# A change to a kernel

A Trainium2 kernel in raw Bass. Each change is traced through the code before it is run; then its result is given, and at the end why.

## The inputs

From the reference program:

~~~python
D_MODEL = 1024
BATCH = 1
SEQ = 1024
DEPTH = 1
D_PLE = 256
D_MIX = D_MODEL
ATTN_HEADS = 8
HEAD_DIM = 64
D_ATTN = ATTN_HEADS * HEAD_DIM
POOL_WINDOWS = (2, 4, 8, 16)
POOL_GROUPS = len(POOL_WINDOWS)
D_POOL = D_MIX - D_ATTN
POOL_CH = D_POOL // POOL_GROUPS
D_IN = 3 * D_ATTN + ATTN_HEADS + D_POOL
D_FF = int(math.ceil(8 * D_MODEL / 3 / 256) * 256)
Q_BLOCK = 128
RMS_EPS = 1e-6
DEPTH_2 = 2
CHUNK = 64
MEM_LEN = 256
MEM_HEADS = 4
MEM_W = MEM_HEADS * HEAD_DIM
MIX_W = D_MODEL
BR_W = MIX_W - MEM_W
A_HEADS = BR_W // HEAD_DIM
B_HEADS = BR_W // (2 * HEAD_DIM)
LORA_W = 64
LORA_A = 64
N_A = DEPTH_2 // 2
N_B = DEPTH_2 - N_A
A_SHIFT = 3 * BR_W + LORA_W + LORA_A
A_IN = A_SHIFT + BR_W + 2 * MEM_W
B_IN = 2 * BR_W + 2 * MEM_W
NORM_EPS = 1e-6
LNX_EPS = 64e-5
_drawn_inputs = setup_inputs
def setup_inputs(seed=0):
    out = dict(first_inputs(seed))
    for name, value in second_inputs(seed + 1).items():
        if name != "x":
            out[name + "_2"] = value
    return out
def setup_inputs(seed=0):
    import zlib
    import numpy as np
    out = dict(_drawn_inputs(seed))
    spreads = {}
    factors = {'mem_norm_2': 8.0,
     'a_w2_2': 8.398,
     'a_lnx_b_2': 13.529,
     'b_lam_k1_2': 4.654,
     'b_subln_2': 15.966,
     'a_a0_2': 6.11,
     'a_k_k_2': 6.032,
     'a_k_a_2': 4.831,
     'a_lnx_w_2': 4.992,
     'kv_norm_2': 3.589}
    for name, (base, spread) in spreads.items():
        noise = np.random.default_rng([zlib.crc32(name.encode()), seed]).standard_normal(out[name].shape)
        drawn = base * np.exp(spread * noise) if base else spread * noise
        out[name] = __import__('jax').numpy.asarray(drawn.astype(out[name].dtype))
    for name, factor in factors.items():
        out[name] = (out[name] * factor).astype(out[name].dtype)
    return out
~~~

## The kernel

This version passes the check below. Parts that the changes do not touch are left out, as marked.

~~~python
import math
from contextlib import ExitStack, contextmanager
import numpy as np
import concourse.bass as bass
import concourse.mybir as mybir
F32 = mybir.dt.float32
F32R = mybir.dt.float32r
ALU = mybir.AluOpType
ACT = mybir.ActivationFunctionType
AX = mybir.AxisListType
ds = bass.ds
P = 128
D = 1024
S = 1024
KT = D // P
ST = S // P
HALF = 512
EPS = 1e-6
NEG = -1.0e30
HD = 64
ATT_H = 8
ATT_W = ATT_H * HD
# ... lines 23 to 27 left out
MEM_W = 256
BR = 768
BT = BR // P
LORA = 64
# ... lines 32 to 39 left out
class Chip:
# ... lines 41 to 43 left out
        self.engines = {"pe": self.pe, "act": self.act, "dve": self.dve, "pool": self.pool}
# ... lines 45 to 52 left out
    def new_sem(self, name, engine=None):
# ... lines 54 to 61 left out
    def mark(self, name, instruction, by=1, label=None):
# ... lines 63 to 72 left out
    def on_act(self, ins, label=None):
        return self.mark("act", ins, label=label)
    def on_dve(self, ins, label=None):
        return self.mark("dve", ins, label=label)
    def on_pool(self, ins, label=None):
        return self.mark("pool", ins, label=label)
# ... lines 79 to 81 left out
    def wait(self, engine, *ticks):
        for t in ticks:
            if t is None:
                continue
            e = self.names[id(engine)]
            if t.loop is not None and t.loop is self.loop:
                self._wait_in_loop(engine, t.sem, t.k, t.base)
                continue
            value = t.base if t.loop is None else t.base + t.loop["per"][t.sem] * (t.loop["n"] - 1) + t.k
            if self.seen.get((e, t.sem, None), 0) < value:
                self.seen[e, t.sem, None] = value
                engine.wait_ge(self.sems[t.sem], value)
# ... lines 94 to 107 left out
    def settle(self, engine):
        if self.loop and self.fresh.pop(self.names[id(engine)], False):
            engine.sem_inc(self.idle, 1)
    @contextmanager
    def fori(self, n):
# ... lines 113 to 123 left out
        for name, ticks in self.events.items():
            if any(t.loop is self.loop for t in ticks):
                self.known["event", self.n_loops, name] = [(t.sem, t.k) for t in ticks if t.loop is self.loop]
        self.loop = None
    def post(self, name, *ticks):
        self.events[name] = ticks
    def need(self, engine, *names):
        for name in names:
            ticks = self.events.get(name, ())
            self.wait(engine, *ticks)
            if self.loop and not any(t.loop is self.loop for t in ticks):
                for sem, k in self.known.get(("event", self.loop["id"], name), ()):
                    per = self.known.get(("per", self.loop["id"], sem), 4096)
                    self._wait_in_loop(engine, sem, k - per, self.loop["base"].get(sem, 0))
# ... lines 138 to 140 left out
    def now(self, name):
        assert self.loop is None
        return Tick(name, None, self.count[name], 0)
    def join(self, *engines):
        for e in engines or self.engines.values():
            self.wait(e, *(self.now(n) for n in self.engines))
# ... lines 147 to 149 left out
    def at(self, col, *shape):
        n = math.prod(shape)
        if (col, n) not in self.pieces:
            self.pieces[col, n] = self.nc.alloc_sbuf_tensor_at(f"r{col}_{n}", [P, n], F32R, offset=self.base + 4 * col)
        ap = self.pieces[col, n][:, :]
        return ap if len(shape) == 1 else ap.rearrange("p (a b) -> p a b", a=shape[0])
# ... lines 156 to 158 left out
    def at(self, col, *shape):
        n = math.prod(shape)
        ap = self.tile[:, col:col + n]
        if len(shape) == 1:
            return ap
        names = "abcd"[:len(shape)]
        sizes = {names[j]: shape[j] for j in range(1, len(shape))}
        return ap.rearrange(f"p ({' '.join(names)}) -> p {' '.join(names)}", **sizes)
# ... lines 167 to 177 left out
def build(nc, A, out, known, upto="all"):
# ... lines 179 to 188 left out
class Kernel:
    X = 0
    HN = 8192
    W = 16384
    WSLOT = FT * P // 2
    CONST = W + 4 * (FT * P // 2)
    BIG = CONST + 3328
    def __init__(self, c, ctx, A, out):
        self.c, self.A, self.out = c, A, out
# ... lines 198 to 200 left out
        self.sb = Mem(nc.alloc_sbuf_tensor_at("sb", [P, cols], F32, offset=base))
        self.sr = Rounded(nc, base)
        self.ps = ctx.enter_context(nc.psum_tensor("ps", [P, 8, HALF], F32))
        self.x = self.sb.at(self.X, KT, S)
        self.hn = self.sb.at(self.HN, KT, S)
# ... lines 206 to 209 left out
        self.scratch_x = nc.dram_tensor("xs", [P, KT, S], F32).ap()
        self.x_kept = self.x_back = None
        col = self.CONST
# ... lines 213 to 220 left out
        self.vec, at = {}, 0
# ... lines 222 to 224 left out
        self.eps, self.lnx_eps, self.stat = const(1), const(1), const(64)
        self.low = const(CH)
# ... lines 227 to 234 left out
    def constants(self):
        c, sb, A = self.c, self.sb, self.A
        I32 = mybir.dt.int32
        def step(ins):
            c.wait(c.pool, c.on_pool(ins))
# ... lines 240 to 267 left out
        c.wait(pool, c.now("pool"))
# ... lines 269 to 277 left out
        c.wait(dve, c.now("pool"))
# ... lines 279 to 281 left out
        c.wait(dve, c.now("dve"))
# ... lines 283 to 288 left out
        c.wait(dve, c.now("dve"))
        for j in range(6):
            c.on_dve(dve.tensor_copy(sf[j], si[j]))
        c.wait(dve, c.now("dve"))
# ... lines 293 to 295 left out
        c.wait(c.sp, c.now("pool"))
        at = 0
# ... lines 298 to 306 left out
        c.wait(c.pe, t, c.now("pool"))
        c.on_pe(c.pe.transpose(self.ps[:, 0, 0:P], rows[:, 0, :], self.ident))
        c.on_pe(c.pe.transpose(self.ps[:, 0, P:2 * P], rows[:, 1, :], self.ident))
        c.wait(dve, c.now("pe"))
        c.on_dve(dve.tensor_copy(self.vecs, self.ps[:, 0, 0:self.n_vec]))
        c.join()
    def load_rows(self, src, n_rows, n_cols, dst, at):
        c, kt = self.c, n_cols // P
        stage = [self.sb.at(at + j * n_cols, n_cols) for j in range(2)]
        c.wait(c.sp, *(c.now(n) for n in c.engines))
        with c.fori(n_rows // (2 * P)) as i:
            for j in range(2):
                c.wait_before(c.sp, f"turned{j}")
                t = c.load(self.io[j], stage[j], src[ds(i * 2 * P + j * P, P), :])
# ... lines 321 to 326 left out
                for b in range((kt + 3) // 4):
                    n = min(4, kt - 4 * b)
                    to = dst[:, 4 * b:4 * b + n, ds(i * 2 * P + j * P, P)]
                    fr = self.ps[:, 2 * j + b, 0:n * P].rearrange("p (a b) -> p a b", a=n)
                    if b == 0:
                        c.wait(c.dve, t)
                        c.on_dve(c.dve.tensor_copy(to, fr), label=f"copied{j}0")
                    else:
                        c.wait(c.act, t)
                        c.on_act(c.act.copy(to, fr), label=f"copied{j}1")
# ... lines 337 to 355 stand in the diff
        c.wait(c.act, t)
        src = self.ps[:, 0:(n + HALF - 1) // HALF, :].rearrange("p a b -> p (a b)")[:, 0:n]
        c.wait(c.act, c.on_act(c.act.activation(out, src, ACT.Ln, bias=eps, scale=1.0 / width)))
        return c.on_act(c.act.activation(out, out, ACT.Exp, scale=-0.5))
    def scale_tiles(self, dst, src, gain, rstd):
        c = self.c
# ... lines 362 to 394 stand in the diff
        self.x_kept = c.load(self.xio, self.scratch_x, self.x)
    def fetch_x(self):
# ... lines 397 to 412 stand in the diff
        at = self.W + 2 * j * self.HI
        raw, hi = self.sb.at(at, nk, P), self.sr.at(at + self.HI, nk, P).bitcast(F32)
        c.need(c.sp, f"wread{j}")
        if width < P:
            c.need(c.dve, f"wread{j}")
            c.wait(c.sp, c.on_dve(c.dve.memset(raw, 0.0)))
        t = c.load(self.wsem[j], raw[:, :, 0:width], w.rearrange("(k p) n -> p k n", p=P)[:, :, ds(column, width)])
        c.wait(c.act, t)
        th = c.on_act(c.act.copy(self.sr.at(at + self.HI, nk, P), raw))
# ... lines 422 to 429 stand in the diff
        return t
    def weight_tile(self, nk, i, j, x, evac, n_cols=S, width=P, banks=0):
        c = self.c
        at = self.W + 2 * j * self.HI
        lo, hi = self.sr.at(at, nk, P), self.sr.at(at + self.HI, nk, P)
        halves = (n_cols + HALF - 1) // HALF
        c.need(c.pe, f"wready{j}")
        for h in range(halves):
            m = min(HALF, n_cols - h * HALF)
# ... lines 439 to 467 stand in the diff
        c = self.c
        width = 2 * P
# ... lines 470 to 476 stand in the diff
            t = c.load(self.wsem[0], raw, wv[:, :, ds(i * width + col, width)])
            c.wait(c.act, t)
            c.wait(c.dve, t)
            parts = []
            for q in range(KT // 2):
                two = raw[:, 2 * q:2 * q + 2, :]
                t = c.on_act(c.act.copy(rh[q], two))
                c.wait(c.dve, t)
                parts.append(c.on_dve(c.dve.tensor_tensor(rl[q], two, rh[q].bitcast(F32), ALU.subtract)))
            for s in range(rows // P):
                bank = self.ps[:, s % 8, 0:width]
                c.need(c.pe, f"vbank{s}")
                for q in range(KT):
                    c.wait(c.pe, parts[q // 2])
                    for n, (a, b) in enumerate(((0, rh), (0, rl), (1, rh))):
# ... lines 492 to 494 left out
                c.post("vread", t)
                to = dst[:, s, ds(i * width, width)]
                e, on_e, cp = (c.dve, c.on_dve, c.dve.tensor_copy) if s % 2 else (c.act, c.on_act, c.act.copy)
                c.wait(e, t)
                c.settle(e)
                c.post(f"vbank{s}", on_e(cp(to, bank)))
        c.post("wread0", t)
        c.join()
    def to(self, dst):
        c = self.c
        def evac(i, j, h, bank, t):
            m = bank.shape[1]
            d = dst(i, j)[:, h * HALF:h * HALF + m]
            e, on_e, cp = (c.dve, c.on_dve, c.dve.tensor_copy) if h else (c.act, c.on_act, c.act.copy)
            c.wait(e, t)
# ... lines 510 to 515 stand in the diff
        sc = self.sb.at(at + 2 * S, 4, S)
        pt = self.sb.at(at + 6 * S, 2, HALF)
        on = self.sb.at(at + 7 * S, 2, P)
        c.on_dve(c.dve.memset(qz, 0.0))
        c.join()
        stat = lambda iq, h: self.stat[:, 4 * ((2 * iq + h) % 16):4 * ((2 * iq + h) % 16) + 4]
        with c.fori(n) as i:
# ... lines 523 to 525 left out
            for h in range(2):
                o = slice(64 * h, 64 * h + 64)
                staged = c.on_act(c.act.activation(qz[o, h, :], q(i)[o, :], ACT.Copy, scale=0.125))
            src, maxed, exped, normed, group = {}, {}, {}, {}, [0]
            def scores(iq):
                nk = nkeys(iq)
                for h in range(2):
# ... lines 533 to 535 left out
                    for b in range(0, nk, HALF):
                        m = min(HALF, nk - b)
                        t = c.pe.matmul(bank[:, b:b + m], qz[:, h, iq * P:(iq + 1) * P], k(i)[:, b:b + m], start=True, stop=True)
                    t = c.on_pe(t)
                    c.post("scored", t)
                    buf, s4 = sc[:, (2 * iq + h) % 4, 0:nk], stat(iq, h)
                    c.wait(c.dve, t)
                    if bias:
                        add, ready = bias(h, iq)
                        c.wait(c.dve, ready)
# ... lines 546 to 579 left out
            def values(iq):
# ... lines 581 to 583 left out
                pending = []
# ... lines 585 to 622 left out
            def turn_out(iq, scaled):
                ob = ps[:, 6 + iq % 2, :]
                c.wait(c.pe, scaled)
                t = c.on_pe(c.pe.transpose(ob[:, P:2 * P], on[:, iq % 2, :], self.ident))
                c.post(f"out{iq % 2}", t)
                c.wait(c.act, t)
                c.settle(c.act)
                c.post(f"obank{iq % 2}", c.on_act(c.act.copy(out(i, iq), ob[:, P:2 * P])))
# ... lines 631 to 633 left out
            for iq in range(ST):
                normalise(iq)
                if iq:
                    scaled = scale(iq - 1, multiplied)
                if iq + 1 < ST:
                    scores(iq + 1)
                if iq:
                    turn_out(iq - 1, scaled)
# ... lines 642 to 645 left out
        c.join()
    def block_one(self):
        self.mixer()
        self.feed_forward()
        self.embedding_gate()
# ... lines 651 to 668 stand in the diff
        fz, fa, fone = sb.at(at + 4160, S), sb.at(at + 5184, S), sb.at(at + 6208, S)
        bf = self.stat[0:ATT_H, 0:1]
        c.wait(c.sp, *(c.now(e) for e in c.engines))
        tb = c.load(self.misc, bf, A["b_forget"].rearrange("l h -> (l h)").rearrange("(h o) -> h o", o=1))
        c.wait(c.dve, tb)
        def forget(h, bank, t):
            c.wait(c.dve, t)
            return c.on_dve(c.dve.tensor_scalar(fz[0:ATT_H, h * HALF:(h + 1) * HALF], bank, bf, None, ALU.add))
        self.linear_once(w_in, KT, 3 * ATT_W, ATT_H, xs, forget)
        z, a, one = fz[0:ATT_H], fa[0:ATT_H], fone[0:ATT_H]
        c.on_dve(c.dve.memset(one, 1.0))
        c.wait(c.act, c.on_act(c.act.activation(a, z, ACT.Abs)))
        c.wait(c.act, c.on_act(c.act.activation(a, a, ACT.Exp, scale=-1.0)))
        t = c.on_act(c.act.activation(a, a, ACT.Ln, bias=self.ones[0:ATT_H, 0:1]))
        c.wait(c.dve, t)
        t = c.on_dve(c.dve.scalar_tensor_tensor(a, z, 0.0, a, ALU.min, ALU.subtract))
        c.wait(c.dve, t)
        t = c.on_dve(c.dve.tensor_tensor_scan(z, one, a, 0.0, ALU.mult, ALU.subtract))
        c.wait(c.sp, t)
        c.load(self.misc, self.scratch_c, z)
        mix = self.hn
# ... lines 690 to 692 left out
        tw = c.load(self.wsem[0], pw, A["w_pool"].rearrange("l g a b -> (l g a) b").rearrange("(g a) b -> a g b", a=P))
        c.join()
        free = None
        for g in range(POOL_G):
            win = 2 << g
            src = u[:, g, :]
            c.wait(c.pool, *(c.now(e) for e in ("dve", "pe")))
            c.wait(c.pool, c.on_pool(c.pool.iota(inv, [[1, S]], base=1, channel_multiplier=0,
# ... lines 701 to 722 left out
        c.post("wread0", c.now("pe"))
        cb, bb = sb.at(at + 7424 + 0, 2, S), sb.at(at + 7424 + 2 * S, 4, S)
        masked = c.pool.to_reg(NEG)
        def rows_of_pair(i):
            c.need(c.sp, "biased")
            self.tc = c.load(self.misc, cb, self.scratch_c[ds(2 * i, 2), :].partition_broadcast(P))
        def bias(h, iq):
# ... lines 730 to 732 left out
            c.settle(c.pool)
            t = c.on_pool(c.pool.affine_select(buf, cb[:, h, 0:(iq + 1) * P], [[-1, (iq + 1) * P]], ALU.is_ge, masked,
                                               base=iq * P, channel_multiplier=1))
            c.post("biased", t)
            return buf, t
        c.wait(c.sp, *(c.now(e) for e in ("pe", "act", "dve", "pool", "misc")))
        self.attention(
            4, lambda i: q[:, ds(i, 1), :].rearrange("p a b -> p (a b)"),
            lambda i: k[:, ds(i, 1), :].rearrange("p a b -> p (a b)"),
            lambda i, j: v[:, j, ds(i * P, P)],
            lambda i, iq: mix[:, ds(i, 1), iq * P:(iq + 1) * P].rearrange("p a b -> p (a b)"),
            at, lambda iq: (iq + 1) * P, bias=bias, per_pair=rows_of_pair)
        for t0, gain in ((0, "g_attn_grp"), (4, "g_pool_grp")):
            tiles = [mix[:, t0 + j, :] for j in range(4)]
            r = sb.at(B, S)
            self.rstd(tiles, S, ATT_W, self.eps, r, B + S)
# ... lines 749 to 770 stand in the diff
            t = c.load(self.wsem[2], raw, w_down[:, ds(2 * i, 2), :])
            c.wait(c.act, t)
            for q in range(2):
                hi = sr.at(down_hi + q * D, D)
                th = c.on_act(c.act.copy(hi, raw[:, q, :]))
                c.wait(c.dve, t, th)
                tl = c.on_dve(c.dve.tensor_tensor(sr.at(down + q * D, D), raw[:, q, :], hi.bitcast(F32), ALU.subtract))
            c.post("down_ready", th, tl)
        def down_part():
            wh, wl, gh, gl = ([sr.at(col + q * S, S) for q in range(2)] for col in (down_hi, down, g_hi, g_lo))
            c.need(c.pe, "down_ready", "g0", "g1")
            for o in range(KT):
                for h in range(2):
                    b = 4 + (2 * o + h) % 4
                    out, tok = slice(o * P, (o + 1) * P), slice(h * HALF, (h + 1) * HALF)
                    c.need(c.pe, f"dbank{b}")
                    t = c.on_pe(self.product(self.ps[:, b, :], lambda q: (wh[q][:, out], wl[q][:, out]),
                                             lambda q: (gh[q][:, tok], gl[q][:, tok]), 2))
                    c.wait(c.dve, t)
                    c.post(f"dbank{b}", c.on_dve(c.dve.tensor_tensor(y[:, o, tok], y[:, o, tok], self.ps[:, b, :], ALU.add)))
            c.post("down_read", t)
        def evac(n):
            gn = g[:, n, :]
            def of(i, j, h, bank, t):
                part = gn[:, h * HALF:(h + 1) * HALF]
                if j == 0:
                    c.need(c.act, f"g{n}")
                    c.wait(c.act, t)
                    self.silu[h] = c.on_act(c.act.activation(part, bank, ACT.Silu))
                    return self.silu[h]
                c.wait(c.dve, t, self.silu[h])
                free = t = c.on_dve(c.dve.tensor_tensor(part, part, bank, ALU.mult))
                if h == 1:
                    c.need(c.act, "down_read")
                    c.need(c.dve, "down_read")
                    c.wait(c.act, t)
                    hi = sr.at(g_hi + n * S, S)
                    th = c.on_act(c.act.copy(hi, gn))
                    c.wait(c.dve, th)
                    tl = c.on_dve(c.dve.tensor_tensor(sr.at(g_lo + n * S, S), gn, hi.bitcast(F32), ALU.subtract))
                    c.post(f"g{n}", th, tl)
                return free
            return of
        self.silu = {}
        def pair(i, first=False, last=False):
            for n in range(2):
                self.fetch(w[1], KT, (2 * i + n) * P, 1)
                self.weight_tile(KT, i, 0, xs, evac(n))
# ... lines 819 to 822 left out
                if not (n and last):
                    self.fetch(w[0], KT, (2 * i + n + 1) * P, 0)
                self.weight_tile(KT, i, 1, xs, evac(n))
        pair(0, first=True)
        with c.fori(FT // 2 - 2) as i:
            pair(i + 1)
        pair(FT // 2 - 1, last=True)
# ... lines 830 to 841 stand in the diff
        r = sb.at(B, S)
        tiles = [e[:, j, :] for j in range(KT)]
        self.rstd(tiles, S, D, self.eps, r, B + S)
        self.scale_tiles(tiles, tiles, self.vec["g_ple"], r)
# ... lines 846 to 851 stand in the diff
            c.wait(c.act, t)
            c.need(c.act, f"gated{j}{h}")
            t = free = c.on_act(c.act.activation(b, bank, ACT.Sigmoid))
            c.wait(c.dve, t)
            part = slice(h * HALF, (h + 1) * HALF)
            c.post(f"gated{j}{h}", c.on_dve(c.dve.tensor_tensor(
# ... lines 858 to 869 stand in the diff
        with c.fori(ST // 2) as i:
            for j in range(2):
                c.wait_before(c.pool, f"turned{j}")
                t = c.on_pool(c.pool.tensor_copy(st[:, j], self.x[:, :, ds(i * 2 * P + j * P, P)]))
# ... lines 874 to 882 left out
                ta = c.on_act(c.act.copy(row[:, j, 0:HALF], ps[:, 2 * j, :]), label=f"a{j}")
                tb = c.on_dve(c.dve.tensor_copy(row[:, j, HALF:D], ps[:, 2 * j + 1, :]), label=f"b{j}")
                c.wait(c.sp, ta, tb)
                c.load(self.io[j], o[ds(i * 2 * P + j * P, P), :], row[:, j, :], label=f"stored{j}")
        c.wait(c.sp, c.now("io0"), c.now("io1"))
# ... lines 888 to 891 left out
    def memory(self):
        c, sb = self.c, self.sb
        B = self.BIG
        self.mhat = sb.at(B + 25600, KT, MEM)
        self.load_rows(self.A["mem_2"].rearrange("b m d -> (b m) d"), MEM, D, self.mhat, B)
        r = sb.at(B, MEM)
        tiles = [self.mhat[:, j, :] for j in range(KT)]
        c.wait(c.dve, self.rstd(tiles, MEM, D, self.eps, r, B + MEM))
        for t in tiles:
            c.on_dve(c.dve.tensor_tensor(t, t, r, ALU.mult))
        c.join()
    def do(self, engine, deps, make):
        c = self.c
        c.wait(engine, *deps)
        return c.mark(c.names[id(engine)], make())
    def layer_a(self):
        c, sb, A, ps = self.c, self.sb, self.A, self.ps
        B = self.BIG
        w_in = A["a_w_in_2"].rearrange("l a b -> (l a) b")
        mix = sb.at(B, KT, S)
        rkv = sb.at(B, 3 * BT, S)
        lora = sb.at(B + 18432, S)
        rs12 = sb.at(B + 19456, S)
        w2, a2 = sb.at(B + 20480, BR), sb.at(B + 20480 + BR, BR)
        zt = [sb.at(B + 22016 + j * (S + 1), S + 1) for j in range(2)]
        dz = sb.at(B + 22016 + 2 * (S + 1), S)
# ... lines 918 to 923 stand in the diff
        c.on_dve(c.dve.memset(w2, 0.0))
        c.on_dve(c.dve.memset(a2, 0.0))
        c.wait(c.sp, c.now("dve"))
        tl = c.load(self.misc, w2[0:LORA, :], A["a_w2_2"].rearrange("l a b -> (l a) b"))
        tl = c.load(self.misc, a2[LORA:P, :], A["a_a2_2"].rearrange("l a b -> (l a) b"))
        c.join()
        def shifted(dst, j, col):
            t = self.do(c.dve, [self.copied[0], self.copied[1]],
                        lambda: c.dve.tensor_tensor(dz, zt[j][:, 0:S], zt[j][:, 1:S + 1], ALU.subtract))
            c.wait(c.dve, t)
            return c.dve.scalar_tensor_tensor(dst, dz, mu[:, col], zt[j][:, 1:S + 1], ALU.mult, ALU.add)
        self.copied = {}
        def evac(i, j, h, bank, t):
            e, on_e, cp = ((c.act, c.on_act, c.act.copy), (c.dve, c.on_dve, c.dve.tensor_copy))[h]
            c.wait(e, t)
            c.need(e, f"shifted{j}")
            free = self.copied[h] = on_e(cp(zt[j][:, 1 + h * HALF:1 + (h + 1) * HALF], bank))
            if h == 1:
                c.need(c.dve, f"shifted{1 - j}")
# ... lines 943 to 952 stand in the diff
        self.linear_once(w_in, KT, 3 * BR, P, xs, evac_lora)
        self.fetch_x()
        sq = [zt[0][:, 0:S], zt[1][:, 0:S]]
        read = [None, None]
        for p in range(BT):
            c.wait(c.act, read[p % 2])
            t = c.on_act(c.act.activation(sq[p % 2], rkv[:, BT + p, :], ACT.Square, scale=self.vec["a_k_k_2"][:, p:p + 1]))
            c.wait(c.pe, t)
            for h in range(2):
                t = c.pe.matmul(ps[0:12, h, :], self.sel[:, p, :], sq[p % 2][:, h * HALF:(h + 1) * HALF],
# ... lines 963 to 969 left out
        c.join()
        c.on_dve(c.dve.memset(reset, 1.0))
        c.wait(c.dve, c.now("dve"))
        c.on_dve(c.dve.memset(reset[:, :, 0:1], 0.0))
        c.wait(c.dve, tl)
# ... lines 975 to 982 stand in the diff
        pe, act, dve, pool, do = c.pe, c.act, c.dve, c.pool, self.do
        F16 = mybir.dt.float16
        rooms = [[self.HN, self.CONST], list(spare)]
# ... lines 986 to 1002 left out
        low, z, zi = buf(), buf(), buf()
# ... lines 1004 to 1006 left out
        V = self.vec
# ... lines 1008 to 1011 left out
        def bank(b, n=BT, w=CH):
# ... lines 1013 to 1211 left out
    def rwkv_norm(self, y, rkv):
        c, sb, ps, do = self.c, self.sb, self.ps, self.do
        yc, sq, rs = (sb.at(self.HN + j * S, S) for j in range(3))
        both = ps[:, 0:2, :].rearrange("p a b -> p (a b)")
        var = ps[:, 2:4, :].rearrange("p a b -> p (a b)")
        one = lambda a, i: a[:, ds(i, 1), :].rearrange("p a b -> p (a b)")
        with c.fori(BT) as i:
# ... lines 1219 to 1223 left out
            t = do(c.dve, [t], lambda: c.dve.tensor_tensor(yc, one(y, i), both, ALU.subtract))
            t = do(c.act, [t], lambda: c.act.activation(sq, yc, ACT.Square))
            c.wait(c.pe, t)
            for h in range(2):
                t = c.pe.matmul(ps[:, 2 + h, :], self.block64, sq[:, h * HALF:(h + 1) * HALF], start=True, stop=True)
# ... lines 1229 to 1231 left out
            w = self.vec["a_lnx_w_2"][:, ds(i, 1)]
            b = self.vec["a_lnx_b_2"][:, ds(i, 1)]
            t = do(c.dve, [t], lambda: c.dve.scalar_tensor_tensor(yc, yc, w, rs, ALU.mult, ALU.mult))
            c.wait(c.dve, t)
            c.on_dve(c.dve.scalar_tensor_tensor(one(y, i), yc, b, rkv[:, ds(i + 2 * BT, 1), :].rearrange("p a b -> p (a b)"),
                                                ALU.add, ALU.add), label="end")
        c.join()
    def finish_layer(self, l, w_in, gate_col, mem_col, xs, mix_at, qg, tmp, tmp2):
        c, sb, A, do = self.c, self.sb, self.A, self.do
        s = sb.at(tmp2, 4, HALF)
        mix = sb.at(mix_at, KT, S)
        def silu_into(i, j, h, bank, t):
            b = s[:, 2 * j + h, :]
            c.wait(c.act, t)
            c.need(c.act, f"gated{j}{h}")
            free = c.on_act(c.act.activation(b, bank, ACT.Silu))
            c.wait(c.dve, free)
# ... lines 1249 to 1257 stand in the diff
        mn = sb.at(tmp, KT, MEM)
        km, vm = sb.at(tmp + 4096, 2, MEM), sb.at(tmp + 4608, 2, MEM_W)
        for j in range(KT):
            c.on_dve(c.dve.tensor_scalar(mn[:, j, :], self.mhat[:, j, :],
                                         self.vec["mem_norm_2"][:, l * KT + j:l * KT + j + 1], None, ALU.mult))
        c.join()
        mn = self.split(tmp, tmp + 2048, tmp, KT, MEM)
        w_kv = A["w_mem_kv_2"][l]
        self.linear(w_kv, KT, lambda i, j: (2 * i + j) * P, 1, mn, self.to(lambda i, j: km[:, j, :]), n_cols=MEM)
        self.linear_tokens(w_kv, MEM_W, 1, mn, vm, rows=MEM)
        one = lambda a, i: a[:, ds(i, 1), :].rearrange("p a b -> p (a b)")
        self.attention(2, lambda i: one(qg, i), lambda i: one(km, i), lambda i, j: vm[:, j, ds(i * P, P)],
                       lambda i, iq: mix[:, ds(i + 6, 1), iq * P:(iq + 1) * P].rearrange("p a b -> p (a b)"),
                       self.HN, lambda iq: MEM)
# ... lines 1272 to 1281 stand in the diff
        w_in = A["b_w_in_2"].rearrange("l a b -> (l a) b")
        mix = sb.at(B, KT, S)
        k = sb.at(B + 8192, BT, S)
        v = sb.at(B + 14336, ST, BR)
# ... lines 1286 to 1293 stand in the diff
        self.fetch_x()
        lam = [sb.at(B + 22528 + 64 * j, HD) for j in range(4)]
        e = [sb.at(B + 22528 + 256 + j, 1) for j in range(3)]
        for a, n in zip(lam, ("q1", "k1", "q2", "k2")):
            t = c.load(self.misc, a, A[f"b_lam_{n}_2"].rearrange("l a -> (l a)").partition_broadcast(P))
        for j in range(2):
            t2 = do(c.dve, [t], lambda: c.dve.tensor_tensor(lam[2 * j], lam[2 * j], lam[2 * j + 1], ALU.mult))
            t2 = do(c.dve, [t2], lambda: c.dve.tensor_reduce(e[j], lam[2 * j], AX.X, ALU.add))
            t2 = do(c.act, [t2], lambda: c.act.activation(e[j], e[j], ACT.Exp))
        t = do(c.dve, [t2], lambda: c.dve.tensor_tensor(e[2], e[1], e[0], ALU.subtract))
        do(c.dve, [t], lambda: c.dve.tensor_scalar(self.neglam, e[2], -LAM_INIT, None, ALU.add))
        t = do(c.pool, [c.now("dve")], lambda: c.pool.iota(dist, [[-1, S]], base=S - P, channel_multiplier=1,
# ... lines 1306 to 1309 left out
        c.join()
        def strip_of(i):
            c.need(c.dve, "bias10", "bias11")
            self.t_strip = c.on_dve(c.dve.tensor_scalar(strip, dist, self.slopes[:, ds(i, 1)], None, ALU.mult))
        self.attention(BT, lambda i: one(mix, i), lambda i: one(k, i), lambda i, j: v[:, j, ds(i * P, P)],
                       lambda i, iq: mix[:, ds(i, 1), iq * P:(iq + 1) * P].rearrange("p a b -> p (a b)"),
                       self.HN, lambda iq: (iq + 1) * P,
# ... lines 1317 to 1319 left out
        c.on_dve(c.dve.tensor_scalar(sub, self.vec["b_subln_2"], 1.0 - LAM_INIT, None, ALU.mult))
        sq, rs = sb.at(self.HN, S), sb.at(self.HN + S, S)
        both = ps[:, 0:2, :].rearrange("p a b -> p (a b)")
        c.join()
        with c.fori(BT) as i:
            for eng in (c.pe, c.act, c.dve):
                c.wait_before(eng, "end")
            t = do(c.act, [], lambda: c.act.activation(sq, one(mix, i), ACT.Square))
            c.wait(c.pe, t)
            for h in range(2):
                t = c.pe.matmul(ps[:, h, :], self.ones, sq[:, h * HALF:(h + 1) * HALF], start=True, stop=True)
            t = c.on_pe(t)
            t = do(c.act, [t], lambda: c.act.activation(rs, both, ACT.Ln, bias=self.eps, scale=1.0 / P))
            t = do(c.act, [t], lambda: c.act.activation(rs, rs, ACT.Exp, scale=-0.5))
# ... lines 1334 to 1339 stand in the diff
    "x", "p", "g_mix_pre", "w_in", "b_forget", "g_attn_grp", "g_pool_grp", "w_pool", "pool_scale", "w_out",
    "g_mix_post", "g_ffn_pre", "w_ffn_gate", "w_ffn_up", "w_ffn_down", "g_ffn_post", "w_ple_proj", "g_ple",
    "w_ple_gate", "mem_2", "pre_norm_2", "post_norm_2", "w_out_2", "mem_norm_2", "w_mem_kv_2", "a_w_in_2",
    "a_shift_mu_2", "a_w0_2", "a_w2_2", "a_a0_2", "a_a2_2", "a_k_k_2", "a_k_a_2", "a_r_k_2", "a_lnx_w_2",
    "a_lnx_b_2", "kv_norm_2", "w_kv_2", "b_w_in_2", "b_lam_q1_2", "b_lam_k1_2", "b_lam_q2_2", "b_lam_k2_2",
    "b_subln_2",
]
def kernel(**inputs):
# ... lines 1348 to 1353 left out
    for _ in range(2):
        nc = _bacc.Bacc("TRN2", target_bir_lowering=False, num_devices=1)
        A = {n: nc.dram_tensor(f"in_{n}", arrays[f"in_{n}"].shape, _mybir.dt.float32, kind="ExternalInput").ap()
             for n in _INS}
        out = nc.dram_tensor("out", (1, S, D), _mybir.dt.float32, kind="ExternalOutput").ap()
        build(nc, A, out, known)
    r = _run(nc, [arrays], core_ids=[0])
    return r.results[0]["out"]
~~~

## The check

Each version is built for the chip and then run in the instruction-level simulator with its race detector on. The run must end, and the outputs must be finite and agree with the reference within bounds. A version can fail by a data race, a semaphore race, a deadlock, NaN or inf, wrong values, a read of memory that it has not written, or a refusal by the build. The simulator fills memory that was never written with NaN and refuses most reads of bytes that still belong to an earlier tile.

## Change 1, to the kernel above

~~~diff
--- before.py
+++ after.py
@@ -337,19 +337,25 @@
         c.join()
     def load_x(self):
         self.load_rows(self.A["x"].rearrange("b s d -> (b s) d"), S, D, self.x, self.BIG)
-    def rstd(self, tiles, n, width, eps, out, tmp):
+    def rstd(self, tiles, n, width, eps, out, tmp, ready=None):
         c = self.c
         acc = self.sb.at(tmp, n)
         sq = [self.sb.at(tmp + n * (1 + j), n) for j in range(2)]
-        c.wait(c.act, *(c.now(e) for e in c.engines))
+        if not ready:
+            c.wait(c.act, *(c.now(e) for e in c.engines))
+            ready = [None] * len(tiles)
+        c.wait(c.act, ready[0])
         t = c.on_act(c.act.activation(acc, tiles[0], ACT.Square))
         added = [None, None]
         for j, tile in enumerate(tiles[1:]):
-            c.wait(c.act, added[j % 2])
+            c.wait(c.act, added[j % 2], ready[j + 1])
             s = c.on_act(c.act.activation(sq[j % 2], tile, ACT.Square))
             c.wait(c.dve, t, s)
             t = added[j % 2] = c.on_dve(c.dve.tensor_tensor(acc, acc, sq[j % 2], ALU.add))
-        c.wait(c.pe, t, *(c.now(e) for e in c.engines))
+        return self.rstd_of(acc, t, n, width, eps, out)
+    def rstd_of(self, acc, summed, n, width, eps, out):
+        c = self.c
+        c.wait(c.pe, summed, *(c.now(e) for e in c.engines))
         for h in range(0, n, HALF):
             m = min(HALF, n - h)
             t = c.on_pe(c.pe.matmul(self.ps[:, h // HALF, 0:m], self.ones, acc[:, h:h + m], start=True, stop=True))
@@ -362,33 +368,52 @@
         c.wait(c.dve, *(c.now(e) for e in c.engines))
         for j in range(len(src)):
             c.on_dve(c.dve.scalar_tensor_tensor(dst[j], src[j], gain[:, j:j + 1], rstd, ALU.mult, ALU.mult))
-    def norm_x(self, gain, hi, tmp):
+    def norm_x(self, gain, hi, tmp, ready=None):
         c = self.c
         c.wait(c.act, self.x_back)
         c.wait(c.dve, self.x_back)
         r = self.sb.at(tmp, S)
         tiles = [self.x[:, j, :] for j in range(KT)]
-        t = self.rstd(tiles, S, D, self.eps, r, tmp + S)
+        self.rstd(tiles, S, D, self.eps, r, tmp + S, ready)
         c.wait(c.dve, *(c.now(e) for e in c.engines))
         c.wait(c.act, self.x_kept)
-        scaled = [c.on_dve(c.dve.scalar_tensor_tensor(self.hn[:, j, :], tiles[j], gain[:, j:j + 1], r, ALU.mult, ALU.mult))
-                  for j in range(KT)]
-        return self.split(self.HN, hi, self.HN, KT, S, scaled)
-    def split(self, src, hi, lo, nk, n, ticks=None):
+        return self.split(self.HN, hi, self.HN, KT, S, lambda j: c.on_dve(c.dve.scalar_tensor_tensor(
+            self.hn[:, j, :], tiles[j], gain[:, j:j + 1], r, ALU.mult, ALU.mult)))
+    def split(self, src, hi, lo, nk, n, make=None):
         c = self.c
         xs = self.sb.at(src, nk, n)
         rh, rl = ([self.sr.at(at + j * n, n) for j in range(nk)] for at in (hi, lo))
-        if not ticks:
-            c.join()
+        ready, pending = [None] * nk, []
+        if not make:
+            for e in (c.act, c.dve, c.pool):
+                c.wait(e, *(c.now(o) for o in c.engines))
+        def low(j, t):
+            e, on_e = (c.pool, c.on_pool) if j % 2 else (c.dve, c.on_dve)
+            c.wait(e, t)
+            ready[j] = (t, on_e(e.tensor_tensor(rl[j], xs[:, j, :], rh[j].bitcast(F32), ALU.subtract)))
         for j in range(nk):
-            if ticks:
-                c.wait(c.act, ticks[j])
-            t = c.on_act(c.act.copy(rh[j], xs[:, j, :]))
-            e, on_e = (c.pool, c.on_pool) if j % 4 == 1 else (c.dve, c.on_dve)
+            if make:
+                c.wait(c.act, make(j))
+            pending.append((j, c.on_act(c.act.copy(rh[j], xs[:, j, :]))))
+            if j:
+                low(*pending.pop(0))
+        low(*pending.pop(0))
+        return rh, rl, ready
+    def add_normed(self, y, gain, tmp, squares=None):
+        c = self.c
+        r = self.sb.at(tmp, S)
+        if squares is None:
+            self.rstd([y[:, j, :] for j in range(KT)], S, D, self.eps, r, tmp + S)
+        else:
+            self.rstd_of(squares, None, S, D, self.eps, r)
+        c.wait(c.dve, *(c.now(e) for e in c.engines))
+        ready = []
+        for j in range(KT):
+            t = c.on_dve(c.dve.scalar_tensor_tensor(y[:, j, :], y[:, j, :], gain[:, j:j + 1], r, ALU.mult, ALU.mult))
+            e, on_e = (c.pool, c.on_pool) if j % 2 else (c.dve, c.on_dve)
             c.wait(e, t)
-            on_e(e.tensor_tensor(rl[j], xs[:, j, :], rh[j].bitcast(F32), ALU.subtract))
-        c.join()
-        return rh, rl
+            ready.append(on_e(e.tensor_tensor(self.x[:, j, :], self.x[:, j, :], y[:, j, :], ALU.add)))
+        return ready
     def keep_x(self):
         c = self.c
         c.wait(c.sp, *(c.now(e) for e in c.engines))
@@ -397,16 +422,10 @@
         c = self.c
         c.wait(c.sp, self.x_kept, *(c.now(e) for e in c.engines))
         self.x_back = c.load(self.xio, self.x, self.scratch_x)
-    def add_normed(self, y, gain, tmp):
-        c = self.c
-        r = self.sb.at(tmp, S)
-        self.rstd([y[:, j, :] for j in range(KT)], S, D, self.eps, r, tmp + S)
-        c.wait(c.dve, *(c.now(e) for e in c.engines))
-        for j in range(KT):
-            t = c.on_dve(c.dve.scalar_tensor_tensor(y[:, j, :], y[:, j, :], gain[:, j:j + 1], r, ALU.mult, ALU.mult))
-            c.wait(c.pool, t)
-            c.on_pool(c.pool.tensor_tensor(self.x[:, j, :], self.x[:, j, :], y[:, j, :], ALU.add))
-        c.join()
+    prefetched = False
+    def prefetch(self, w, column, nk=KT):
+        self.fetch(w, nk, column, 0)
+        self.prefetched = True
     HI = FT * P // 2
     def fetch(self, w, nk, column, j, width=P):
         c = self.c
@@ -422,8 +441,9 @@
         c.wait(c.dve, t, th)
         tl = c.on_dve(c.dve.tensor_tensor(self.sr.at(at, nk, P), raw, hi, ALU.subtract))
         c.post(f"wready{j}", th, tl)
-    def product(self, bank, w, x, nk):
+    def product(self, bank, w, x, nk, ready=lambda q: ()):
         for q in range(nk):
+            self.c.wait(self.c.pe, *ready(q))
             (wh, wl), (xh, xl) = w(q), x(q)
             for n, (a, b) in enumerate(((wh, xh), (wh, xl), (wl, xh))):
                 t = self.c.pe.matmul(bank, a, b, start=(q == 0 and n == 0), stop=(q == nk - 1 and n == 2))
@@ -439,29 +459,35 @@
             part = slice(h * HALF, h * HALF + m)
             bank = self.ps[:, banks + 2 * j + h, 0:m]
             c.need(c.pe, f"lbank{j}{h}")
-            t = self.product(bank, lambda q: (hi[:, q, :], lo[:, q, :]), lambda q: (x[0][q][:, part], x[1][q][:, part]), nk)
+            t = self.product(bank, lambda q: (hi[:, q, :], lo[:, q, :]), lambda q: (x[0][q][:, part], x[1][q][:, part]), nk,
+                             lambda q: x[2][q])
             t = c.on_pe(t)
             if h == halves - 1:
                 c.post(f"wread{j}", t)
             c.post(f"lbank{j}{h}", evac(i, j, h, bank[0:width], t))
-    def linear(self, w, nk, column, n, x, evac, n_cols=S):
+    def linear(self, w, nk, column, n, x, evac, n_cols=S, then=None):
         c = self.c
-        c.wait(c.pe, *(c.now(e) for e in c.engines))
-        self.fetch(w, nk, column(0, 0), 0)
+        if not self.prefetched:
+            self.fetch(w, nk, column(0, 0), 0)
+        self.prefetched = False
         def pair(i, last):
             self.fetch(w, nk, column(i, 1), 1)
             self.weight_tile(nk, i, 0, x, evac, n_cols)
             if not last:
                 self.fetch(w, nk, column(i + 1, 0), 0)
+            elif then:
+                then()
             self.weight_tile(nk, i, 1, x, evac, n_cols)
         if n > 1:
             with c.fori(n - 1) as i:
                 pair(i, False)
         pair(n - 1, True)
-        c.join()
+        if not then:
+            c.join()
     def linear_once(self, w, nk, col, width, x, evac, n_cols=S):
-        self.c.wait(self.c.pe, *(self.c.now(e) for e in self.c.engines))
-        self.fetch(w, nk, col, 0, width)
+        if not self.prefetched:
+            self.fetch(w, nk, col, 0, width)
+        self.prefetched = False
         self.weight_tile(nk, 0, 0, x, lambda i, j, h, bank, t: evac(h, bank, t), n_cols, width)
         self.c.join()
     def linear_tokens(self, w, col, blocks, x, dst, rows=S):
@@ -470,7 +496,7 @@
         raw = self.sb.at(self.W, KT, width)
         rl, rh = ([self.sr.at(at + j * 2 * width, 2, width) for j in range(KT // 2)] for at in (self.W, self.W + KT * width))
         wv = w.rearrange("(k p) n -> p k n", p=P)
-        c.wait(c.pe, *(c.now(e) for e in c.engines))
+        c.wait(c.pe, *(c.now(e) for e in c.engines), *x[2][-1])
         c.need(c.sp, "wread0", "wread1")
         with c.fori(blocks) as i:
             c.need(c.sp, "vread")
@@ -510,6 +536,25 @@
             c.settle(e)
             return on_e(cp(d, bank))
         return evac
+    def to_squared(self, dst, tmp):
+        c = self.c
+        acc, sq = self.sb.at(tmp, S), self.sb.at(tmp + S, S)
+        c.wait(c.dve, *(c.now(e) for e in c.engines))
+        t = c.on_dve(c.dve.memset(acc, 0.0))
+        c.post("squared0", t)
+        c.post("squared1", t)
+        def evac(i, j, h, bank, t):
+            part = slice(h * HALF, (h + 1) * HALF)
+            c.wait(c.act, t)
+            c.need(c.act, f"squared{h}")
+            ts = c.on_act(c.act.activation(sq[:, part], bank, ACT.Square))
+            c.settle(c.act)
+            t = c.on_act(c.act.copy(dst(i, j)[:, part], bank))
+            c.wait(c.dve, ts)
+            c.need(c.dve, f"squared{h}")
+            c.post(f"squared{h}", c.on_dve(c.dve.tensor_tensor(acc[:, part], acc[:, part], sq[:, part], ALU.add)))
+            return t
+        return evac, acc
     def attention(self, n, q, k, v, out, at, nkeys, bias=None, per_pair=None, diff=False):
         c, ps = self.c, self.ps
         qz = self.sb.at(at, 2, S)
@@ -651,18 +696,19 @@
     def mixer(self):
         c, sb, A, ps = self.c, self.sb, self.A, self.ps
         B = self.BIG
-        w_in = A["w_in"].rearrange("l a b -> (l a) b")
+        w_in, w_out = (A[n].rearrange("l a b -> (l a) b") for n in ("w_in", "w_out"))
         q, k = sb.at(B, 4, S), sb.at(B + 4096, 4, S)
         v = sb.at(B + 8192, ST, ATT_W)
         at = B + 12288
         LEAD = 16
         u = sb.at(at, POOL_G, LEAD + S)
+        self.prefetch(w_in, 0)
         xs = self.norm_x(self.vec["g_mix_pre"], B + 17472, B)
         def qk(i, j):
             return sb.at(B, KT, S)[:, ds(2 * i + j, 1), :].rearrange("p a b -> p (a b)")
-        self.linear(w_in, KT, lambda i, j: (2 * i + j) * P, 4, xs, self.to(qk))
+        u0 = 3 * ATT_W + ATT_H
+        self.linear(w_in, KT, lambda i, j: (2 * i + j) * P, 4, xs, self.to(qk), then=lambda: self.prefetch(w_in, u0))
         c.on_pool(c.pool.memset(u[:, :, 0:LEAD], 0.0))
-        u0 = 3 * ATT_W + ATT_H
         self.linear(w_in, KT, lambda i, j: (2 * i + j) * P + u0, 2, xs,
                     self.to(lambda i, j: u[:, ds(2 * i + j, 1), LEAD:].rearrange("p a b -> p (a b)")))
         self.linear_tokens(w_in, 2 * ATT_W, 2, xs, v)
@@ -749,22 +795,23 @@
             self.scale_tiles(tiles, tiles, self.vec[gain], r)
         c.join()
         y = sb.at(B + 4096, KT, S)
+        self.prefetch(w_out, 0)
         mix = self.split(self.HN, B + 12288, self.HN, KT, S)
-        self.linear(A["w_out"].rearrange("l a b -> (l a) b"), KT, lambda i, j: (2 * i + j) * P, 4, mix,
-                    self.to(lambda i, j: y[:, ds(2 * i + j, 1), :].rearrange("p a b -> p (a b)")))
-        self.add_normed(y, self.vec["g_mix_post"], B)
+        evac, squares = self.to_squared(lambda i, j: y[:, ds(2 * i + j, 1), :].rearrange("p a b -> p (a b)"), B + 20480)
+        self.linear(w_out, KT, lambda i, j: (2 * i + j) * P, 4, mix, evac)
+        self.x_ready = self.add_normed(y, self.vec["g_mix_post"], B, squares)
     def feed_forward(self):
         c, sb, sr, A = self.c, self.sb, self.sr, self.A
         B = self.BIG
         y = sb.at(B + 8192, KT, S)
         down, down_hi = B + 16384, B + 18432
         g_hi, g_lo, g = B + 20480, B + 22528, sb.at(B + 24576, 2, S)
-        xs = self.norm_x(self.vec["g_ffn_pre"], B, B + 8192)
         w = [A[n].rearrange("l a b -> (l a) b") for n in ("w_ffn_gate", "w_ffn_up")]
         w_down = A["w_ffn_down"].rearrange("l a b -> (l a) b").rearrange("(k p) n -> p k n", p=P)
+        self.fetch(w[0], KT, 0, 0)
+        xs = self.norm_x(self.vec["g_ffn_pre"], B, B + 20480, self.x_ready)
+        c.wait(c.pool, *(c.now(e) for e in c.engines))
         c.wait(c.dve, c.on_pool(c.pool.memset(y, 0.0)))
-        c.wait(c.pe, *(c.now(e) for e in c.engines))
-        self.fetch(w[0], KT, 0, 0)
         def fetch_down(i):
             raw = sb.at(down, 2, D)
             c.need(c.sp, "down_read")
@@ -830,12 +877,14 @@
         down_part()
         c.join()
         self.add_normed(y, self.vec["g_ffn_post"], B)
+        c.join()
     def embedding_gate(self):
         c, sb, A = self.c, self.sb, self.A
         B = self.BIG
         pT = sb.at(B, PLE // P, S)
         self.load_rows(A["p"].rearrange("l b s d -> (l b s) d"), S, PLE, pT, B + 2 * S)
         e = self.hn
+        w_gate = A["w_ple_gate"].rearrange("l a b -> (l a) b")
         pT = self.split(B, B + 2 * S, B, PLE // P, S)
         self.linear(A["w_ple_proj"].rearrange("l a b -> (l a) b"), PLE // P, lambda i, j: (2 * i + j) * P, 4, pT,
                     self.to(lambda i, j: e[:, ds(2 * i + j, 1), :].rearrange("p a b -> p (a b)")))
@@ -846,6 +895,7 @@
         c.join()
         s = sb.at(B, 4, HALF)
         y = sb.at(B + 2048, KT, S)
+        self.prefetch(w_gate, 0)
         xs = self.split(self.X, B + 10240, B + 18432, KT, S)
         def gate(i, j, h, bank, t):
             b = s[:, 2 * j + h, :]
@@ -858,12 +908,13 @@
                 y[:, ds(2 * i + j, 1), part].rearrange("p a b -> p (a b)"), b,
                 e[:, ds(2 * i + j, 1), part].rearrange("p a b -> p (a b)"), ALU.mult)))
             return free
-        self.linear(A["w_ple_gate"].rearrange("l a b -> (l a) b"), KT, lambda i, j: (2 * i + j) * P, 4, xs, gate)
+        self.linear(w_gate, KT, lambda i, j: (2 * i + j) * P, 4, xs, gate)
         for j in range(KT):
             c.on_dve(c.dve.tensor_tensor(self.x[:, j, :], self.x[:, j, :], y[:, j, :], ALU.add))
         c.join()
     def store(self):
         c, ps = self.c, self.ps
+        c.join()
         o = self.out.rearrange("b s d -> (b s) d")
         st = self.sb.at(self.BIG, 2, KT, P)
         row = self.sb.at(self.BIG + 2 * D, 2, D)
@@ -918,6 +969,7 @@
         reset = sb.at(B + 22016, BT, CH)
         mu = self.vec["a_shift_mu_2"]
         self.keep_x()
+        self.prefetch(w_in, 0)
         xs = self.norm_x(self.vec["pre_norm_2"][:, 0:KT], self.X, B)
         for j in range(2):
             c.on_dve(c.dve.memset(zt[j][:, 0:1], 0.0))
@@ -943,10 +995,12 @@
                 ins = shifted(rkv[:, ds(2 * i + j, 1), :].rearrange("p a b -> p (a b)"), j, ds(2 * i + j, 1))
                 c.post(f"shifted{j}", c.on_dve(ins))
             return free
-        self.linear(w_in, KT, lambda i, j: (2 * i + j) * P, 9, xs, evac)
+        self.linear(w_in, KT, lambda i, j: (2 * i + j) * P, 9, xs, evac, then=lambda: self.prefetch(w_in, 3 * BR))
         def evac_lora(h, bank, t):
+            c.need(c.act, "shifted0")
             self.copied[h] = self.do(c.act, [t], lambda: c.act.copy(zt[0][:, 1 + h * HALF:1 + (h + 1) * HALF], bank))
             if h == 1:
+                c.need(c.dve, "shifted0", "shifted1")
                 t = c.on_dve(shifted(lora, 0, slice(18, 19)))
                 self.do(c.act, [t], lambda: c.act.activation(lora[0:LORA, :], lora[0:LORA, :], ACT.Tanh))
             return self.copied[h]
@@ -975,8 +1029,9 @@
         c.join()
         self.rwkv(rkv, lora, rs12, w2, a2, reset, (B + 22016 + BR // 2, B + 25600))
         self.rwkv_norm(mix, rkv)
+        gate0 = 3 * BR + 2 * LORA
+        self.prefetch(w_in, gate0)
         xs = self.norm_x(self.vec["pre_norm_2"][:, 0:KT], B + 12288, B + 20480)
-        gate0 = 3 * BR + 2 * LORA
         self.finish_layer(0, w_in, gate0, gate0 + BR, xs, B, sb.at(B + 8192, 4, S), B + 12288, B + 20480)
     def rwkv(self, rkv, lora, rs12, w2, a2, reset, spare):
         c, sb, ps = self.c, self.sb, self.ps
@@ -1249,9 +1304,10 @@
             d = mix[:, ds(2 * i + j, 1), h * HALF:(h + 1) * HALF].rearrange("p a b -> p (a b)")
             c.post(f"gated{j}{h}", c.on_dve(c.dve.tensor_tensor(d, d, b, ALU.mult)))
             return free
-        self.linear(w_in, KT, lambda i, j: (2 * i + j) * P + gate_col, 3, xs, silu_into)
+        self.linear(w_in, KT, lambda i, j: (2 * i + j) * P + gate_col, 3, xs, silu_into,
+                    then=lambda: self.prefetch(w_in, mem_col))
         self.linear(w_in, KT, lambda i, j: (2 * i + j) * P + mem_col, 1, xs,
-                    self.to(lambda i, j: qg[:, j, :]))
+                    self.to(lambda i, j: qg[:, j, :]), then=lambda: self.prefetch(w_in, mem_col + MEM_W))
         self.linear(w_in, KT, lambda i, j: (2 * i + j) * P + mem_col + MEM_W, 1, xs,
                     lambda i, j, h, bank, t: do(c.act, [t], lambda: c.act.activation(
                         qg[:, 2 + j, h * HALF:(h + 1) * HALF], bank, ACT.Silu)))
@@ -1272,10 +1328,11 @@
         for j in range(2):
             c.on_dve(c.dve.tensor_tensor(mix[:, 6 + j, :], mix[:, 6 + j, :], qg[:, 2 + j, :], ALU.mult))
         c.join()
+        self.prefetch(A["w_out_2"][l], 0)
         mix = self.split(mix_at, tmp, mix_at, KT, S)
-        self.linear(A["w_out_2"][l], KT, lambda i, j: (2 * i + j) * P, 4, mix,
-                    self.to(lambda i, j: self.hn[:, ds(2 * i + j, 1), :].rearrange("p a b -> p (a b)")))
-        self.add_normed(self.hn, self.vec["post_norm_2"][:, l * KT:(l + 1) * KT], tmp)
+        evac, squares = self.to_squared(lambda i, j: self.hn[:, ds(2 * i + j, 1), :].rearrange("p a b -> p (a b)"), tmp + 8192)
+        self.linear(A["w_out_2"][l], KT, lambda i, j: (2 * i + j) * P, 4, mix, evac)
+        self.x_ready = self.add_normed(self.hn, self.vec["post_norm_2"][:, l * KT:(l + 1) * KT], tmp, squares)
     def layer_b(self):
         c, sb, A, ps, do = self.c, self.sb, self.A, self.ps, self.do
         B = self.BIG
@@ -1286,8 +1343,10 @@
         dist, strip = sb.at(B + 20480, S), sb.at(B + 21504, S)
         one = lambda a, i: a[:, ds(i, 1), :].rearrange("p a b -> p (a b)")
         self.keep_x()
-        xs = self.norm_x(self.vec["pre_norm_2"][:, KT:2 * KT], B + 8192, B + 16384)
+        self.prefetch(w_in, 0)
+        xs = self.norm_x(self.vec["pre_norm_2"][:, KT:2 * KT], B + 8192, B + 16384, self.x_ready)
         self.linear(w_in, KT, lambda i, j: (2 * i + j) * P, 3, xs, self.to(lambda i, j: one(mix, 2 * i + j)))
+        self.prefetch(A["w_kv_2"], 0)
         xs = self.norm_x(self.vec["kv_norm_2"], self.X, B + 8192)
         self.linear(A["w_kv_2"], KT, lambda i, j: (2 * i + j) * P, 3, xs, self.to(lambda i, j: one(k, 2 * i + j)))
         self.linear_tokens(A["w_kv_2"], BR, 3, xs, v)
@@ -1334,6 +1393,7 @@
             c.wait(c.dve, t)
             c.on_dve(c.dve.scalar_tensor_tensor(one(mix, i), one(mix, i), sub, rs, ALU.mult, ALU.mult), label="end")
         c.join()
+        self.prefetch(w_in, BR)
         xs = self.norm_x(self.vec["pre_norm_2"][:, KT:2 * KT], B + 12288, B + 20480)
         self.finish_layer(1, w_in, BR, 2 * BR, xs, B, sb.at(B + 8192, 4, S), B + 12288, B + 20480)
 _INS = [
~~~

### Trace

1. The hunks, in order.
 - `rstd` takes `ready`; its tail becomes `rstd_of` (PSUM banks 0-1).
 - `norm_x` passes a `make` callback; `split` drops both joins, returns `ready`, and puts odd tiles on Pool.
 - `add_normed` alternates DVE/Pool, returns ticks, has no join.
 - `prefetch` fetches slot 0 early; `product` waits `ready(q)` on PE; `linear` gains `then`, which drops its closing join; `linear_once` and `linear_tokens` are adapted.
 - `to_squared` is new: `acc`, `sq`, events `squared0/1`.
 - The mixer, feed-forward, gate, `layer_a`, `finish_layer` and `layer_b` use these; `store` and feed-forward gain a join.

2. Geometry: D_FF = 2816, FT = 22, so `HI` = 1408. Slot 0 is W..W+2816 and slot 1 is W+2816..W+5632 = CONST. A slot uses 1024 columns at its base and 1024 at +1408.

3. `split` with `make`, src = lo = HN. For j=0: DVE writes hn[0], ACT waits that tick and copies to rh[0]. For j=1: DVE writes hn[1], ACT copies, then `low(0)` on DVE waits ACT copy 0 and overwrites hn[0]. At the end `low(7)` runs on Pool. Does Pool see the DVE write of hn[7]? Its wait on the ACT tick follows ACT's wait on `make(7)`. The only other reader of hn[j], the ACT copy, is the tick waited on. Every `ready[j]` is filled by the final `low`.

4. The opening PE wait is gone from `linear`. Can PE overwrite banks 0-1 while `Ln` reads them? The first product waits `ready(0)`, whose ACT copy is queued after `Ln`; the Trainium skill's PSUM page calls the ScalarE queue strict FIFO, and the copy also waits a DVE tick that follows `c.wait(c.dve, *(c.now(e) ...))`. Banks 2-3 have `lbank1h` or an earlier join.

5. The mixer evacuates q to B, where `r` and the squares sat. By the end of the first tile PE has waited on `ready[0..7]`, so all eight `make` reads of `r` are done. ACT and DVE evacuations wait that PE tick. The PE waits are first emitted inside `fori`; their ticks have `loop` None, so each is a constant threshold that stays met on trips 2 and 3.

6. `then=`: in the last pair, tile 0 posts `wread0`, then `prefetch` has SP need `wread0`, load slot 0 and post `wready0`; tile 1 uses slot 1. `self.prefetched = False` precedes `pair`, so the flag set by `then` survives for the next linear. Slot 1's next load needs `wread1` from that last tile 1, and banks are guarded by `lbank{j}{h}`. No cyclic wait appears: the slot-0 load waits only on tile 0, queued earlier on PE.

7. `layer_a` without a join before `linear_once`: does ACT overwrite zt[0] while DVE still shifts tile 16? `c.need(c.act, "shifted0")` waits that DVE tick. `dz` is shared, and `c.need(c.dve, "shifted0", "shifted1")` precedes its rewrite; `shifted` then waits both new copies. Width is P = 128, matching the prefetched default, at column `3 * BR`.

8. `finish_layer` chains three linears. silu's banks are returned through ACT ticks; qg begins at B+8192, clear of mix tiles 0-5 and of hi at B+12288. The scratch `s` at B+20480 lies on `r`, whose reads precede the PE tick. The third linear has no `then`, so it joins before `mn` overwrites hi.

9. Is the prefetch after `rwkv` safe? `rooms` starts at HN and reaches CONST, so W is scratch there. `join` waits only for pe, act, dve and pool, so SP is not covered by it. The earlier placement of that fetch followed `norm_x`, which gives SP no instruction in either version, and both use `need(c.sp, "wread0")`. SP's wait set is thus unchanged; the ordering itself lies in left-out rwkv lines. The same comparison covers `w_out`, `w_gate` and the layer-b prefetches: no SP wait stood between old and new positions. In `layer_a`, `keep_x` has SP wait on all engines first.

10. `to_squared`. DVE zeroes `acc` after waiting on all engines and posts both events. First trip, j=0, h=0: ACT waits the bank, needs `squared0` (the memset), squares into sq[0:512], copies the bank; DVE waits `ts`, needs `squared0`, adds, posts. For j=1 ACT needs that add before rewriting sq[0:512]. On trip 2, j=0 needs the preceding trip's j=1 add through `known`; the final pair after the loop uses the last-trip value. The bank is freed by the copy's tick, behind Square on ACT. Both operations are legal ScalarE PSUM reads. Mixer y is B+4096..12288, hi B+12288..20480, acc B+20480..21504, sq to B+22528: disjoint. In `finish_layer` the places are tmp+8192 and tmp+9216, clear of hi.

11. `rstd_of(squares, None, ...)`: the `None` is skipped and PE waits all engines after linear's join. `add_normed` then has DVE scale y[j], and DVE or Pool waits that tick and adds into x[j]. Pool operands are SBUF.

12. `feed_forward` with `x_ready`: ACT writes acc at B+21504, the old `sq`, whose DVE reads the linear's join covered. It waits `ready[0]`, then `ready[j + 1]` per tile. `r` goes to B+20480 over `squares`, already read by PE before the first `Ln`. hi at B..B+8192 covers the old `r` and y[0..3], read by DVE and Pool; DVE waits all engines before `make(0)` and ACT waits `make`. Pool waits all engines before zeroing y at B+8192..16384. The down buffer at B+16384 was mix hi: `fetch(w[1], ..., 1)` has SP need `wread1`, the last PE read of that linear, and it opens `pair(0)`.

13. `layer_b` with `x_ready`: squares land at B+17408..20480, old hi, PE joined. hn is still read by Pool's adds, but DVE waits all engines before rewriting it. hi at B+8192..16384 covers the old `r` at B+12288, read before `make`. `keep_x` has SP wait for the new x. The kv norm writes hi onto X after `c.wait(c.act, self.x_kept)`, and tile j only after `make(j)` read it.

14. The remainder: `linear_tokens` waits `x[2][-1]` plus everything; `split` without `make` still waits ACT, DVE and Pool; `store` joins before reading x. `c.settle` sits between two ACT operations, and its purpose is in left-out lines.

15. The riskiest new access is `layer_a`'s unjoined `linear_once` writing zt[0] and dz; the added needs of `shifted0` and `shifted1` close it. Squaring in the evacuation is closed by `squared{h}`. Nothing printed yields a fault, so a pass is forecast, with residual doubt on the left-out loop helpers.

Verdict before the run: it passes the check (chance of passing: 82 in 100).

### Result

The version passed the check.

## Why change 1 passed

A near version failed with a data race:

~~~text
PsumBankConflict: PSUM bank conflict (core 0): DVE READ(ps) and the earlier Activation READ(ps) both use PSUM bank 0, partitions 0-31, and nothing orders them: the earlier instruction is Activation instruction #297 and engine DVE is only synchronized with Activation instructions through #296.
Prior Instruction I-3209 : ACT Activation wait:S[s_dve]>=R[Activation_tmp_3206] out=[dt.float32@sb_57_set+46848:[[53200, 128], [1, 512]]] in=[dt.float32@ps_set:[[4096, 128], [1, 512]], 0, 1, 0] func=ActivationFunctionType.Square  update:S[s_act]++1
[cut]
~~~

From that version to this one:

~~~diff
--- before.py
+++ after.py
@@ -465,6 +465,5 @@
             if h == halves - 1:
                 c.post(f"wread{j}", t)
-            t = evac(i, j, h, bank[0:width], t)
-            c.post(f"lbank{j}{h}", *(t if isinstance(t, tuple) else (t,)))
+            c.post(f"lbank{j}{h}", evac(i, j, h, bank[0:width], t))
     def linear(self, w, nk, column, n, x, evac, n_cols=S, then=None):
         c = self.c
@@ -542,5 +541,7 @@
         acc, sq = self.sb.at(tmp, S), self.sb.at(tmp + S, S)
         c.wait(c.dve, *(c.now(e) for e in c.engines))
-        c.on_dve(c.dve.memset(acc, 0.0))
+        t = c.on_dve(c.dve.memset(acc, 0.0))
+        c.post("squared0", t)
+        c.post("squared1", t)
         def evac(i, j, h, bank, t):
             part = slice(h * HALF, (h + 1) * HALF)
@@ -548,10 +549,10 @@
             c.need(c.act, f"squared{h}")
             ts = c.on_act(c.act.activation(sq[:, part], bank, ACT.Square))
-            c.wait(c.dve, t)
-            c.settle(c.dve)
-            t = c.on_dve(c.dve.tensor_copy(dst(i, j)[:, part], bank))
+            c.settle(c.act)
+            t = c.on_act(c.act.copy(dst(i, j)[:, part], bank))
             c.wait(c.dve, ts)
+            c.need(c.dve, f"squared{h}")
             c.post(f"squared{h}", c.on_dve(c.dve.tensor_tensor(acc[:, part], acc[:, part], sq[:, part], ALU.add)))
-            return ts, t
+            return t
         return evac, acc
     def attention(self, n, q, k, v, out, at, nkeys, bias=None, per_pair=None, diff=False):
@@ -997,6 +998,8 @@
         self.linear(w_in, KT, lambda i, j: (2 * i + j) * P, 9, xs, evac, then=lambda: self.prefetch(w_in, 3 * BR))
         def evac_lora(h, bank, t):
+            c.need(c.act, "shifted0")
             self.copied[h] = self.do(c.act, [t], lambda: c.act.copy(zt[0][:, 1 + h * HALF:1 + (h + 1) * HALF], bank))
             if h == 1:
+                c.need(c.dve, "shifted0", "shifted1")
                 t = c.on_dve(shifted(lora, 0, slice(18, 19)))
                 self.do(c.act, [t], lambda: c.act.activation(lora[0:LORA, :], lora[0:LORA, :], ACT.Tanh))
~~~

The easiest break was `to_squared`, where one matmul bank is now read twice: for the square and for the copy out. In the passing version both reads are ACT's: `ts = c.on_act(c.act.activation(sq[:, part], bank, ACT.Square))`, then `t = c.on_act(c.act.copy(dst(i, j)[:, part], bank))`. The Trainium skill's PSUM page says the ScalarE queue is strict FIFO. Returning the copy's tick therefore also covers the square when `lbank{j}{h}` is posted.

In the near version the copy was `c.dve.tensor_copy`, behind only `c.wait(c.dve, t)`, the PE tick. `c.wait(c.dve, ts)` came after it, so nothing ordered the two reads. The message names ACT Square on bank 0, writing column 46848. With CONST = 22016 and BIG = 25344, that is B + 21504, the `sq` of `to_squared`; bank 0 means j=0, h=0. The DVE reader is not named; it is likely that `tensor_copy`. Posting both ticks protected PE only.

The rule comes from the message (two engines, one bank, nothing ordering them). The PSUM page agrees: ScalarE and VectorE reads of one bank and quadrant collide, reads against reads included, and colliding reads mostly return wrong data. The near version on a chip: not run.

The memset's posts of `squared0`/`squared1`, DVE's need of `squared{h}` and the `shifted0`/`shifted1` needs also differ; no run shows a failure there.

The trace in hindsight. The forecast was right. Step 10 decided it: it puts the copy "behind Square on ACT" and frees the bank by the copy's tick. It did not state that a second reading engine would collide, so the bank rule itself went unnamed. Step 10 also covered the memset's posts and DVE's need of `squared{h}`, and step 7 closed the remaining near-version difference, the `zt[0]` and `dz` reuse. Step 9 rested partly on left-out rwkv lines and step 14 on the left-out purpose of `settle`; the pass settles both for the simulator only.

To carry over. When an evacuation gains a second read of a PSUM bank, check that both reads sit on one engine or that a wait orders them; two reads by ScalarE and VectorE collide as well.
